# A change to a kernel

A Trainium2 kernel in raw Bass. Each change is traced through the code before it is run; then its result is given, and at the end why.

## The inputs

From the reference program:

~~~python
D_MODEL = 1024
BATCH = 1
SEQ = 512
DEPTH = 1
D_CONV = D_MODEL // 2
CONV_W = 3
D_RWKV = D_MODEL // 2
HEAD_SIZE = 64
N_HEADS = D_RWKV // HEAD_SIZE
DECAY_LORA = 64
ICLR_LORA = 64
GATE_LORA = 128
GN_EPS = 64e-5
D_FF = 2816
RMS_EPS = 1e-6
COLS_A = 3 * D_CONV
COLS_B = 3 * D_RWKV + DECAY_LORA + ICLR_LORA + GATE_LORA
COLS_G = 2 * D_MODEL
COLS_IN = COLS_A + COLS_B + COLS_G
SPLIT_B = [D_RWKV, 2 * D_RWKV, 3 * D_RWKV, 3 * D_RWKV + DECAY_LORA, 3 * D_RWKV + DECAY_LORA + ICLR_LORA]
_first_inputs = first_inputs
_narrow_inputs = first_inputs
DEPTH_2 = 2
GRID_W = 64
MIX_WIDTH = 2 * D_MODEL
FOURIER_WIDTH = MIX_WIDTH // 2
N_FOURIER_GROUPS = 4
FOURIER_GROUP = FOURIER_WIDTH // N_FOURIER_GROUPS
ATTN_WIDTH = MIX_WIDTH - FOURIER_WIDTH
HEAD_DIM = 128
N_Q_HEADS = ATTN_WIDTH // HEAD_DIM
N_KV_HEADS = 2
Q_PER_KV = N_Q_HEADS // N_KV_HEADS
KV_WIDTH = N_KV_HEADS * HEAD_DIM
Q_BLOCK = 128
ROPE_THETA = 10000.0
ROPE_AXIS_DIM = HEAD_DIM // 2
N_RNN_BLOCKS = 16
def setup_inputs(seed=0):
    out = dict(first_inputs(seed))
    for name, value in second_inputs(seed + 1).items():
        if name != "x":
            out[name + "_2"] = value
    return out
def setup_inputs(seed=0):
    import zlib
    import numpy as np
    out = dict(_drawn_inputs(seed))
    spreads = {}
    factors = {'even_norm_2': 8.0,
     'even_w_in_2': 5.885,
     'fourier_w_2': 5.977,
     'q_gain_2': 8.0,
     'k_gain_2': 8.0,
     'even_w_out_2': 5.898,
     'odd_norm_2': 64.0,
     'odd_w_in_2': 26.776,
     'conv_w_2': 27.6,
     'conv_b_2': 64.0,
     'gate_a_w_2': 64.0,
     'gate_a_b_2': 64.0,
     'gate_x_w_2': 60.144,
     'gate_x_b_2': 64.0,
     'rglru_lambda_2': 64.0,
     'odd_w_out_2': 26.592,
     'final_norm_2': 8.091}
    for name, (base, spread) in spreads.items():
        noise = np.random.default_rng([zlib.crc32(name.encode()), seed]).standard_normal(out[name].shape)
        drawn = base * np.exp(spread * noise) if base else spread * noise
        out[name] = __import__('jax').numpy.asarray(drawn.astype(out[name].dtype))
    for name, factor in factors.items():
        out[name] = (out[name] * factor).astype(out[name].dtype)
    return out
~~~

## The kernel

This version passes the check below. Parts that the changes do not touch are left out, as marked.

~~~python
from contextlib import ExitStack
import concourse.bass as bass
from concourse import mybir
ACT = mybir.ActivationFunctionType
ALU = mybir.AluOpType
AX_X = mybir.AxisListType.X
F32 = mybir.dt.float32
FR = mybir.dt.float32r
I32 = mybir.dt.int32
I8 = mybir.dt.int8
P = 128
T = 512
D = 1024
KD = D // P
KF = 2816 // P
BLK = 8
HEADS, HS = 8, 64
NJ = HEADS * HS // P
CH = 128
NCH = T // CH
EPS_RMS, EPS_GN = 1e-6, 64e-5
LEVELS = 7
QT = T // P
NRB = 16
INV_SQRT_E = 0.6065306597126334
COLS = {}
# ... lines 27 to 36 left out
NCOLS = _at
N_UP, N_DOWN = 2 * KF, KF
N_MIX, N_CONV, N_GATES, N_MERGE, N_WO = 14, 12, 16, 8, 8
K0, R0, V0 = 2, 6, 10
V_BANKS = (5, 6, 0, 1)
BONUS, ROOTS = (4, 5, 6, 3), (2, 3, 6, 7)
GATES = 4
N_PAIR, N_QK, N_HALF, N_RNN = 16, 10, 8, 32
NBLOCKS = 2 * (N_UP + N_DOWN) + N_MIX + N_CONV + N_GATES + N_MERGE + N_WO + N_PAIR + N_QK + 2 + 8 + 2 * N_HALF + N_RNN + 16
def col(par, name, i=0, n=1):
    return par[:, bass.ds(COLS[name] + i, n)]
def tile(buf, i):
    return buf[:, bass.ds(i, 1), :].rearrange("p a t -> p (a t)")
class Chain:
    def __init__(self, eng, sem):
        self.eng, self.sem, self.base, self.k, self.at = eng, sem, 0, 0, None
    def link(self, ins):
        ins.then_inc(self.sem, 1)
        self.k += 1
        self.eng.wait_ge(self.sem, self.base + self.k if self.at is None else self.at + (self.base + self.k))
    def enter(self, i, per):
        self.base, self.k, self.per, self.at = self.base + self.k, 0, per, i * per
    def leave(self, trips):
        assert self.k == self.per, (self.k, self.per)
        self.base, self.k, self.at = self.base + trips * self.per, 0, None
def program(nc, gate_store, xT, wstream, params, mats, masks, lora, gup, rope, dft_c, dft_s, fw, fw_mid, rgates, outT):
    with ExitStack() as ctx:
        def sb(name, shape, dt=F32, on=ctx):
            return on.enter_context(nc.sbuf_tensor(name, shape, dt))
        def sem(name):
            return ctx.enter_context(nc.semaphore(name))
        ps = ctx.enter_context(nc.psum_tensor("ps", [P, 8, T], F32))
# ... lines 69 to 72 left out
        par = sb("par", [P, NCOLS])
        mat = sb("mat", [P, 5, P])
        ones, bones, ident, perm, spread = (mat[:, k, :] for k in range(5))
        lev8 = sb("lev8", [P, LEVELS, 2, P], I8)
        tri8 = sb("tri8", [P, 4, P], I8)
        sq = sb("sq", [P, 2, T])
# ... lines 79 to 107 left out
            mix = sb("mix", [P, 14, T], F32, a)
            wd = sb("wd", [P, NJ, T], F32, a)
            kk = sb("kk", [P, NJ, T], F32, a)
# ... lines 111 to 116 left out
            dif = sb("dif", [P, 2, T], F32, a)
            kroot = sb("kroot", [P, NJ, T], F32, a)
        lora_s, gup_s = tok[:, 0, :], tok[:, 1, :]
# ... lines 120 to 169 left out
        v_chain = sem("vector_chain")
# ... lines 171 to 175 left out
        def x_at(k):
            return KD * (k - 1 if k < 5 else k)
        def h_at(k):
            return KD * (k if k < 3 else k - 1)
        ffn = [{q: sem(f"ffn{k}_{q}") for q in ("g", "u", "silu", "t", "hi", "hid")} for k in range(2)]
        mx_s = {q: sem(f"mixer_{q}") for q in (
            "small_loaded", "ya", "raw", "mix", "lora_in", "lora_mm", "lora_ev", "kk_sq", "kk_done", "kk_w", "gd", "gsig",
            "spilled_0", "spilled_1", "refilled_0", "refilled_1")}
# ... lines 184 to 227 left out
            def split(s):
                nc.gpsimd.tensor_scalar(w_hi[:, s, :], w_raw[:, s, :], 1.0, 0.0, ALU.mult, ALU.add).then_inc(w_hi_done, 1)
            def rest(s):
                nc.gpsimd.tensor_tensor(w_lo[:, s, :], w_raw[:, s, :], w_hi[:, s, :].bitcast(F32), ALU.subtract
                                        ).then_inc(w_split, 1)
# ... lines 233 to 246 left out
        def _(pe):
            mm = nc.tensor.matmul
            def mm3(out, s, k, hi, lo, start, stop, n=P):
                w = slice(k * n, (k + 1) * n)
                mm(out, w_hi[:, s, w], hi, start=start, stop=False)
                mm(out, w_hi[:, s, w], lo, start=False, stop=False)
                return mm(out, w_lo[:, s, w], hi, start=False, stop=stop)
            def dense(n, s, bank, hi, lo):
                pe.wait_ge(w_split, n + 1)
                for k in range(BLK):
                    last = mm3(ps[:, bank, :], s, k, hi[:, k, :], lo[:, k, :], k == 0, k == BLK - 1)
                last.then_inc(w_done, 1)
            def sum_squares(k):
                pe.wait_ge(nrm["acc"], (KD - 1) * (k + 1))
                mm(ps[:, 7, :], ones, root[:, 0, :], start=True, stop=True).then_inc(nrm["ss"], 1)
            def dense_third(n, sums):
                pe.wait_ge(w_split, n + 1)
                for k in range(BLK):
                    if k == BLK // 2:
                        sums()
                    last = mm3(ps[:, 2, :], 0, k, h_hi[:, k, :], h_lo[:, k, :], k == 0, k == BLK - 1)
                last.then_inc(w_done, 1)
            def dense_first(k, n):
                def high(s, m):
                    w = slice(m * P, (m + 1) * P)
                    mm(ps[:, s, :], w_hi[:, s, w], h_hi[:, m, :], start=(m == 0), stop=False)
                    mm(ps[:, s, :], w_lo[:, s, w], h_hi[:, m, :], start=False, stop=False)
                def low(s, m):
                    return mm(ps[:, s, :], w_hi[:, s, m * P:(m + 1) * P], h_lo[:, m, :], start=False, stop=(m == KD - 1))
# ... lines 276 to 288 left out
                last.then_inc(w_done, 1)
            def residual(name, nk, hi, lo, ready, base=0, free=(), between=None):
                def step(n, s, k, start, stop):
                    pe.wait_ge(ready, k + (base + 1))
                    pe.wait_ge(w_split, n + 1)
                    for m in range(KD):
                        last = mm3(ps[:, m, :], s, m, tile(hi, k), tile(lo, k), start, stop)
                        if stop and m < KD - 1:
                            last.then_inc(s_bank, 1)
                    last.then_inc(w_done, 1)
                f = first[name]
                if between is None:
                    for k in range(2):
                        step(f + k, k, k, k == 0, False)
                else:
                    for k in range(2):
                        pe.wait_ge(ready, k + (base + 1))
# ... lines 306 to 309 left out
                    for k in range(2):
# ... lines 311 to 313 left out
                        last.then_inc(w_done, 1)
                with pe.Fori(0, nk // 2 - 2) as i:
                    for s in range(2):
                        step(2 * i + (f + 2 + s), s, 2 * i + (2 + s), False, False)
                for k in range(nk - 2, nk):
                    step(f + k, k % 2, k, False, k == nk - 1)
            def ffn_up(k, name):
                q = ffn[k]
                f = first[name]
                dense_first(2 * k, f)
                dense_third(f + 2, lambda: sum_squares(2 * k))
                dense(f + 3, 1, 3, h_hi, h_lo)
                with pe.Fori(0, KF // 2 - 1) as i:
                    for s in range(4):
                        pe.wait_ge(q["u"] if s % 2 else q["g"], 2 * i + (s // 2 + 1))
                        dense(4 * i + (f + 4 + s), s % 2, s, h_hi, h_lo)
            pe.wait_ge(s_mat, 16)
            ffn_up(0, "up0")
            pe.wait_ge(ffn[0]["u"], KF)
            residual("down0", KF, hid_hi, hid_lo, ffn[0]["hid"])
            f = first["mix"]
            dense_first(1, f)
            dense_third(f + 2, lambda: sum_squares(1))
            dense(f + 3, 1, 3, h_hi, h_lo)
            for s in range(2):
                pe.wait_ge(mx_s["raw"], s + 1)
                dense(f + 4 + s, s, s, h_hi, h_lo)
            with pe.Fori(0, N_MIX // 2 - 3) as i:
                for s in range(2):
                    pe.wait_ge(mx_s["raw"], 2 * i + (s + 5))
                    dense(2 * i + (f + 6 + s), s, s, h_hi, h_lo)
            pe.wait_ge(mx_s["small_loaded"], 32)
            pe.wait_ge(mx_s["lora_in"], 3)
            pe.wait_ge(nrm["root"], 2)
            for n in range(4 * NJ):
                kind, j = n // NJ, n % NJ
                w = slice(j * P, (j + 1) * P)
                if kind == 2:
                    pe.wait_ge(mx_s["kk_sq"], j + 1)
                if n >= 6:
                    pe.wait_ge(mx_s["lora_ev"], n - 5)
                a, b = ((lora_s[0:64, w], sq[0:64, 0, :]), (lora_s[64:128, w], tmp[64:128, 0, :]),
                        (bones, dif[:, j % 2, :]), (gup_s[:, w], sq[:, 1, :]))[kind]
                mm(ps[:, 2 + n % 6, :], a, b, start=True, stop=True).then_inc(mx_s["lora_mm"], 1)
            f = first["conv"]
            pe.wait_ge(mx_s["raw"], N_MIX)
            for n in range(N_CONV):
                if n == 2:
                    pe.wait_ge(mx_s["lora_ev"], 4 * NJ)
                if n >= 6 and n % 3 == 0:
                    pe.wait_ge(mx_s["ya"], n // 3 - 1)
                dense(f + n, n % 2, n % 6, h_hi, h_lo)
            f = first["gates"]
            def dense_part(n, s, bank, half):
                if half == 0:
                    pe.wait_ge(w_split, n + 1)
                for k in range(4 * half, 4 * half + 4):
                    last = mm3(ps[:, bank, :], s, k, h_hi[:, k, :], h_lo[:, k, :], k == 0, k == BLK - 1)
                if half == 1:
                    last.then_inc(w_done, 1)
            def chunk(c):
                pe.wait_ge(rw["ops"], c + 1)
                pe.wait_ge(rw["vc"], c + 1)
                for q, src in enumerate((bc, kc_, root)):
                    for j in range(NJ):
                        w = slice(j * P, (j + 1) * P)
                        a = src[:, j, :] if q < 2 else root[:, 0, w]
                        last = nc.tensor.transpose(ps[:, q, w], a, ident)
                    last.then_inc(rw["tr"], 1)
                for h in range(HEADS):
                    j, p0 = h // 2, HS * (h % 2)
                    pp = slice(p0, p0 + HS)
                    bank = 4 + h % 4
                    if h >= 4:
                        pe.wait_ge(rw["sc"], HEADS * c + (h - 3))
                    mm(ps[:, bank, 0:256], bc[pp, j, :], ar[pp, j, :, :].rearrange("p a t -> p (a t)"), start=True, stop=True)
# ... lines 390 to 397 left out
                for l in range(LEVELS):
                    for g in range(2):
                        if l >= 1:
                            pe.wait_ge(rw["xx"], 4 * LEVELS * c + (4 * (l - 1) + 2 * g + 2))
                        for h in range(4 * g, 4 * g + 4):
                            last = mm(ps[:, g, (h % 4) * P:(h % 4 + 1) * P], scores[:, h, 0, :],
                                      xx[:, h, 0, :] if l else ident, start=True, stop=True)
                        last.then_inc(rw["t1mm"], 1)
                    if l == 0:
# ... lines 407 to 451 left out
                if type(c) is int:
                    pe.wait_ge(rw["y"], 2 * NCH)
                    for j in range(NJ):
                        mm(ps[:, j, :], bones, wd[:, j, :], start=True, stop=True).then_inc(po["mean"], 1)
                    pe.wait_ge(rw["s"], NCH + 1)
                    for j in range(NJ):
                        pe.wait_ge(po["rk"], j + 1)
                        if j == NJ - 1:
                            pe.wait_ge(po["yc"], NJ)
                        mm(ps[:, BONUS[j], :], bones, mix[:, K0 + j, :], start=True, stop=True).then_inc(po["bonus"], 1)
                    for j in range(NJ):
                        pe.wait_ge(po["sq"], j + 1)
# ... lines 464 to 473 left out
            def merge_a(n, s):
                pe.wait_ge(w_split, n + 1)
                for k in range(NJ):
                    mm3(ps[:, 4 * s, :], s, k, ya_hi[:, k, :], ya_lo[:, k, :], k == 0, k == NJ - 1)
            def merge_b(s, ready=None):
                for k in range(NJ):
                    if ready is not None:
                        pe.wait_ge(ready, k + 1)
                    last = mm3(ps[:, 4 * s + 1, :], s, NJ + k, yb_hi[:, k, :], yb_lo[:, k, :], k == 0, k == NJ - 1)
                last.then_inc(w_done, 1)
            def merge(n, s):
                merge_a(n, s)
                merge_b(s)
# ... lines 487 to 507 left out
            def pairs(name, ls, gs, behind_norm):
# ... lines 509 to 517 left out
                with pe.Fori(0, 3) as i:
                    for s in range(4):
                        pe.wait_ge(gs if s % 2 else ls, 2 * i + (s // 2 + 1))
                        dense(4 * i + (f + 4 + s), s % 2, s, h_hi, h_lo)
            pairs("pair0", ev["l0"], ev["g0"], True)
# ... lines 523 to 525 left out
            def channels(g):
                for t in range(QT):
                    if g >= 1:
                        pe.wait_ge(ev["chan"], QT * (g - 1) + t + 1)
                    for k in range(2):
                        last = mm(ps[:, t, 0:257], left[:, 2 * g + k, t * P:(t + 1) * P], dftc[:, k, :],
                                  start=(k == 0), stop=(k == 1))
                    last.then_inc(ev["chmm"], 1)
            def tokens(g):
                pe.wait_ge(ev["chan"], QT * (g + 1))
                if g >= 1:
                    pe.wait_ge(ev["fmix"], g)
                for part in range(2):
                    for t in range(QT):
                        last = mm(ps[:, 4, :], chan[:, t, P * part:P * part + P], dfts[:, part * QT + t, :],
                                  start=(part == 0 and t == 0), stop=(part == 1 and t == QT - 1))
                last.then_inc(ev["sqmm"], 1)
            def mixed(g):
                pe.wait_ge(ev["fmix"], g + 1)
                for e in range(2):
                    if g >= 1:
                        pe.wait_ge(ev["t"], 2 * g - 1 + e)
                    mm(ps[:, 6 + e, :], fws[:, (2 * g) * 2 + e, :], fmix[:, g, 0:T], start=True, stop=False)
                    mm(ps[:, 6 + e, :], fws[:, (2 * g + 1) * 2 + e, :], fmix[:, g, T:0:-1], start=False, stop=False)
                    mm(ps[:, 6 + e, :], fw128[0:4, 2 * g + e, :], ymid[0:4, :], start=False, stop=True
                       ).then_inc(ev["fwmm"], 1)
# ... lines 552 to 568 left out
            def project(n, s):
                if type(n) is not int or n >= 2:
                    pe.wait_ge(at["raw"], n - 1)
                dense(n + f, s, s, h_hi, h_lo)
            def sum_head(u):
                pe.wait_ge(at["sq"], u + 1)
                if type(u) is not int or u >= 1:
                    pe.wait_ge(at["root"], u)
                mm(ps[:, 2, :], ones, sq[:, 0, :], start=True, stop=True).then_inc(at["ssmm"], 1)
            def swap_halves(u, s):
                pe.wait_ge(at["qn"], u + 1)
                if type(u) is not int or u >= 1:
                    pe.wait_ge(at["qk"], u)
                mm(ps[:, 3, :], perm, qn[:, s, :], start=True, stop=True).then_inc(at["rot"], 1)
# ... lines 583 to 590 left out
            for t in range(QT):
                last = nc.tensor.transpose(ps[:, 4, t * P:(t + 1) * P], rinv[:, 0, t * P:(t + 1) * P], ident)
            last.then_inc(ev["col"], 1)
            f = first["v"]
            pe.wait_ge(at["raw"], 10)
# ... lines 596 to 609 left out
            def score(v, g):
                pe.wait_ge(at["qr"], v + 1)
                if type(v) is not int or v >= 1:
                    pe.wait_ge(at["exp"], QT * v)
                for t in range(QT):
                    mm(ps[:, 4 + t, :], qr[:, g, t * P:(t + 1) * P], left[:, g, :], start=True, stop=True).then_inc(at["smm"], 1)
            def head_gate(v, s, bank=3):
                if type(v) is not int or v >= 1:
                    pe.wait_ge(at["ag"], v)
                dense(v + first["ag"], s, bank, h_hi, h_lo)
            def turn(v, g):
                for t in range(QT):
                    pe.wait_ge(at["prob"], QT * v + (t + 1))
                    if type(v) is not int or QT * v + t >= 2:
                        pe.wait_ge(at["pt"], QT * v + (t - 1))
                    for k in range(QT):
                        last = nc.tensor.transpose(ps[:, t % 2, k * P:(k + 1) * P], prob[:, g, t, k * P:(k + 1) * P], ident)
                    last.then_inc(at["tr"], 1)
            def weigh(v, g):
                pe.wait_ge(at["pt"], QT * v + QT)
                if type(v) is not int or v >= 1:
                    pe.wait_ge(at["t"], v)
                for t in range(QT):
                    last = mm(ps[:, 2, :], vt[:, t, g * P:(g + 1) * P], probT[:, t, :], start=(t == 0), stop=(t == QT - 1))
                last.then_inc(at["pv"], 1)
            def head(v, g):
                score(v, g)
                head_gate(v, g)
                turn(v - 1, 1 - g)
                weigh(v - 1, 1 - g)
# ... lines 640 to 651 left out
            def last_head(k):
                if k == 0:
                    turn(7, 1)
                else:
                    weigh(7, 1)
                    pe.wait_ge(at["t"], HEADS)
            residual("eo1", KD, z_hi, z_lo, at["z"], free=(3, 4, 5, 6, 7), between=last_head)
            f = first["rnn"]
            def gates(b, s):
                pe.wait_ge(rg[f"w{s}"], 8 * b + (16 - 8 * s))
                pe.wait_ge(rg["xc"], b + 1)
                if type(b) is not int or b >= 1:
                    pe.wait_ge(rg["ri"], 4 * b)
                for k in range(4):
                    last = mm(ps[:, 4 + k, :], rg_w[:, s, k, :], xc[:, s, :], start=True, stop=True)
                last.then_inc(rg["gmm"], 1)
# ... lines 668 to 690 left out
            def last_gates(k):
                if k == 0:
                    gates(NRB - 1, 1)
                else:
                    pe.wait_ge(rg["ri"], 4 * NRB)
                    pe.wait_ge(rg["g"], NRB)
# ... lines 697 to 699 left out
        def _(act):
            A = nc.scalar.activation
            own = Chain(act, a_chain)
            def norm(k, where, g=None):
                def x_stands(m):
                    if k > 0:
                        act.wait_ge(nrm["x"], x_at(k) + m + 1)
                    elif m % 2 == 0:
                        act.wait_ge(s_x[m // 2], 16)
                        act.wait_ge(s_par, 16)
                if where == "h":
                    for m in range(KD):
                        x_stands(m)
                        A(h_hi[:, m, :], x[:, m, :], ACT.Copy, scale=col(par, g, m)).then_inc(nrm["hi"], 1)
                for m in range(KD):
                    if where != "h":
# ... lines 716 to 719 left out
                act.wait_ge(nrm["ss"], k + 1)
                A(root[:, 0, :], ps[:, 7, :], ACT.Sqrt, bias=col(par, "eps_rms"), scale=1.0 / D).then_inc(nrm["root"], 1)
            def two_norms():
                for m in range(KD):
                    act.wait_ge(nrm["x"], x_at(3) + m + 1)
                    A(h_hi[:, m, :], x[:, m, :], ACT.Copy, scale=gain2[:, m:m + 1]).then_inc(nrm["hi"], 1)
                for k in (3, 4):
                    for m in range(KD):
                        if k == 4 or m >= 2:
                            act.wait_ge(nrm["acc"], (KD - 1) * k + (max(1, m - 2) if m >= 2 else m - 1))
                        A(sq[:, m % 2, :], x[:, m, :], ACT.Square, scale=1.0 if k == 3 else col(par, "final_norm", m)
                          ).then_inc(nrm["sq"], 1)
                act.wait_ge(nrm["ss"], 4)
                A(tmp[:, 0, :], ps[:, 7, :], ACT.Sqrt, bias=col(par, "eps_rms"), scale=1.0 / D).then_inc(nrm["root"], 1)
                act.wait_ge(nrm["ss"], 5)
                A(root[:, 0, :], ps[:, 6, :], ACT.Sqrt, bias=eps2[:], scale=1.0 / D).then_inc(nrm["root"], 1)
            def ffn_up(k, name):
                q = ffn[k]
                with act.Fori(0, KF // 2) as i:
                    for s in range(2):
                        act.wait_ge(q["g"], 2 * i + (s + 1))
                        A(gate_s[:, s, :], gate_s[:, s, :], ACT.Silu).then_inc(q["silu"], 1)
                        act.wait_ge(q["t"], 2 * i + (s + 1))
                        act.sem_inc(s_act_pass, 1)
                        nc.scalar.copy(tile(hid_hi, 2 * i + s), hid_t[:, s, :]).then_inc(q["hi"], 1)
            act.wait_ge(rg["lexp"], 1)
            A(lam[:, 1, :], lam[:, 0, :], ACT.Exp, scale=-1.0).then_inc(rg["lexp"], 1)
            norm(0, "h", "ffn1_norm")
            ffn_up(0, "up0")
            act.wait_ge(w_done, first["mix"])
            act.dma_start(lora_s, lora).then_inc(mx_s["small_loaded"], 16)
            act.dma_start(gup_s, gup).then_inc(mx_s["small_loaded"], 16)
            norm(1, "h", "mix_norm")
            act.wait_ge(mx_s["mix"], 2)
            A(sq[0:64, 0, :], mix[0:64, 0, :], ACT.Tanh).then_inc(mx_s["lora_in"], 1)
            nc.scalar.copy(tmp[64:128, 0, :], mix[64:128, 0, :]).then_inc(mx_s["lora_in"], 1)
            A(sq[:, 1, :], mix[:, 1, :], ACT.Sigmoid).then_inc(mx_s["lora_in"], 1)
            for n in range(4 * NJ):
                kind, j = n // NJ, n % NJ
                act.wait_ge(mx_s["lora_mm"], n + 1)
                bank = ps[:, 2 + n % 6, :]
                if kind == 0:
                    A(wd[:, j, :], bank, ACT.Sigmoid, bias=col(par, "w0", j)).then_inc(mx_s["lora_ev"], 1)
                elif kind == 1:
                    A(bb[:, j, :], bank, ACT.Sigmoid, bias=col(par, "a0", j)).then_inc(mx_s["lora_ev"], 1)
                elif kind == 2:
                    A(kroot[:, j, :], bank, ACT.Sqrt).then_inc(mx_s["lora_ev"], 1)
                else:
                    nc.scalar.copy(gg[:, j, :], bank).then_inc(mx_s["lora_ev"], 1)
            act.wait_ge(mx_s["lora_ev"], NJ)
            for j in range(NJ):
                A(wd[:, j, :], wd[:, j, :], ACT.Exp, scale=-INV_SQRT_E).then_inc(mx_s["kk_w"], 1)
            def chunk_inputs(c):
                if type(c) is not int or c >= 1:
                    act.wait_ge(rw["umm"], c)
                nc.scalar.copy(root[:, 0, :].rearrange("p (j t) -> p j t", j=NJ),
                               mix[:, V0:V0 + NJ, bass.ds(c * CH, CH)]).then_inc(rw["vc"], 1)
                if type(c) is int and c == 0:
                    act.wait_ge(mx_s["ya"], NJ)
                for h in range(HEADS):
                    for z in range(2):
                        last = nc.scalar.copy(xx[:, h, z, :], ident)
                last.then_inc(rw["reset"], 1)
            def gate_tile(c, n):
                act.wait_ge(mx_s["gd"], GATES * c + (n + 1))
                A(mix[:, n % 2, :], mix[:, n % 2, :], ACT.Sigmoid).then_inc(mx_s["gsig"], 1)
                act.wait_ge(mx_s["gsig"], GATES * c + (n + 1))
                act.dma_start(gate_store[bass.ds(GATES * c + n, 1)].rearrange("a p t -> p (a t)"), mix[:, n % 2, :]
                              ).then_inc(mx_s[f"spilled_{n % 2}"], 16)
            def chunk(c, follows=True):
                for q in range(3):
                    act.wait_ge(rw["tr"], 3 * c + (q + 1))
                    nc.scalar.copy(tok[:, q, :], ps[:, q, :]).then_inc(rw["tok"], 1)
                for l in range(1, LEVELS):
                    for g in range(2):
                        act.wait_ge(rw["t1mm"], 2 * LEVELS * c + (2 * l + g + 1))
                        nc.scalar.copy(t1[:, 4 * g:4 * g + 4, :].rearrange("p h t -> p (h t)"), ps[:, g, :]).then_inc(rw["t1"], 1)
                    if l == 1:
                        gate_tile(c, 0)
                act.wait_ge(rw["rhsmm"], c + 1)
                rhs = sq[:, 0, :].rearrange("p (j e v) -> p e j v", j=NJ, e=2)
                for e in range(2):
                    last = nc.scalar.copy(rhs[:, e], ps[:, 2 + e, 0:256].rearrange("p (j v) -> p j v", j=NJ))
                last.then_inc(rw["rhs"], 1)
                act.wait_ge(rw["umm"], c + 1)
                nc.scalar.copy(sq[:, 1, :], ps[:, 0, :]).then_inc(rw["u"], 1)
                gate_tile(c, 1)
                if follows:
                    chunk_inputs(c + 1)
                gate_tile(c, 2)
                if not follows:
                    for j in range(NJ):
                        act.wait_ge(po["yc"], j + 1)
                        A(kk[:, j, :], wd[:, j, :], ACT.Square).then_inc(po["sq"], 1)
                    act.wait_ge(rw["s"], NCH + 1)
                    for s in range(2):
# ... lines 816 to 820 left out
                    act.wait_ge(po["var"], 1)
                    A(bb[:, 0, :], ps[:, 0, :], ACT.Sqrt, bias=col(par, "eps_gn"), scale=1.0 / HS).then_inc(po["root"], 1)
                gate_tile(c, 3)
            chunk_inputs(0)
            with act.Fori(0, NCH - 1) as c:
                chunk(c)
            chunk(NCH - 1, follows=False)
# ... lines 828 to 832 left out
            def merge(m, s, more):
                act.wait_ge(po["mg_t"], m + 1)
                act.sem_inc(s_act_pass, 1)
                nc.scalar.copy(tile(mg_hi, m), mt[:, s, 1, :]).then_inc(po["mg_hi"], 1)
                if more:
                    act.dma_start(sga[:, s], gate_store[bass.ds(2 * m + 4, 2)].rearrange("a p t -> p a t")
                                  ).then_inc(mx_s[f"refilled_{s}"], 16)
            with act.Fori(0, KD // 2 - 1) as i:
                for s in range(2):
                    merge(2 * i + s, s, True)
# ... lines 843 to 852 left out
            def pairs(gs, rs):
                with act.Fori(0, 4) as i:
                    for s in range(2):
                        act.wait_ge(gs, 2 * i + (s + 1))
                        act.sem_inc(s_act_pass, 1)
                        A(tile(right, 2 * i + s), tile(right, 2 * i + s), ACT.Silu).then_inc(rs, 1)
# ... lines 859 to 872 left out
            def square_head(u):
                if type(u) is not int or u >= 1:
                    act.wait_ge(at["ssmm"], u)
                act.wait_ge(at["raw"], u + 1)
                act.sem_inc(s_act_pass, 1)
                A(sq[:, 0, :], tile(left, u), ACT.Square).then_inc(at["sq"], 1)
            def root_head(u):
                act.wait_ge(at["ssmm"], u + 1)
                if type(u) is not int or u >= 1:
                    act.wait_ge(at["qn"], u)
                A(root[:, 0, :], ps[:, 2, :], ACT.Sqrt, bias=col(par, "eps_rms"), scale=1.0 / P).then_inc(at["root"], 1)
            square_head(0)
            with act.Fori(0, 9) as i:
# ... lines 886 to 888 left out
            def copy_turned(v):
                if type(v) is not int or v >= 1:
                    act.wait_ge(at["pv"], v)
                for t in range(QT):
                    act.wait_ge(at["tr"], QT * v + (t + 1))
                    nc.scalar.copy(probT[:, :, t * P:(t + 1) * P], ps[:, t % 2, :].rearrange("p (k t) -> p k t", k=QT)
                                   ).then_inc(at["pt"], 1)
            def z_part(v):
                act.wait_ge(at["t"], v + 1)
                act.sem_inc(s_act_pass, 1)
                nc.scalar.copy(tile(z_hi, v), tmp[:, 1, :]).then_inc(at["hi"], 1)
            def exps(v, g):
                if type(v) is not int or v >= 2:
                    act.wait_ge(at["tr"], QT * v - QT)
                for t in range(QT):
                    act.wait_ge(at["max"], QT * v + (t + 1))
                    A(prob[:, g, t, :], ps[:, 4 + t, :], ACT.Exp, bias=mx[:, 16 * g + t:16 * g + t + 1], scale=P ** -0.5,
                      accum_out=mx[:, 16 * g + 4 + t:16 * g + 5 + t]).then_inc(at["exp"], 1)
            def silu(v, g):
                act.wait_ge(at["ag"], v + 1)
                A(right[:, g, :], right[:, g, :], ACT.Silu).then_inc(at["silu"], 1)
            def head(v, g):
                exps(v, g)
                copy_turned(v - 1)
                z_part(v - 1)
                silu(v, g)
# ... lines 915 to 926 left out
            def block_gates(b, s, acquire):
                act.wait_ge(rg["gmm"], b + 1)
                if acquire:
                    act.wait_ge(rg["y"], b - 1)
                for k in range(4):
                    name, d = ("gate_a_b_2", "gate_x_b_2")[k % 2], k // 2
                    A(ri[:, s, k, :], ps[:, 4 + k, :], ACT.Sigmoid, bias=col(par, name, b + 16 * d)).then_inc(rg["ri"], 1)
                act.dma_start(rg_w[:, s], rgates[bass.ds(b + 2, 1)].rearrange("a p k q -> p (a k) q")
                              ).then_inc(rg[f"w{s}"], 16)
# ... lines 936 to 953 left out
            def pair_values(b):
                for s in range(2):
                    act.wait_ge(rg["t"], b + (s + 1))
                    act.sem_inc(s_act_pass, 1)
                    nc.scalar.copy(tile(y_hi, b + s), th[:, s, 1, :]).then_inc(rg["hi"], 1)
# ... lines 959 to 971 left out
        def _(dve):
            V = nc.vector
            own = Chain(dve, v_chain)
            def norm(k, where, g):
                if where == "h":
                    for m in range(KD):
                        dve.wait_ge(nrm["hi"], h_at(k) + m + 1)
                        rest_of_h(m, g)
                sum_up(k)
                if where != "h":
                    done = s_out_t if where == "out" else nrm["x"]
                    for m in range(KD):
                        V.scalar_tensor_tensor(out=x[:, m, :], in0=x[:, m, :], scalar=col(par, g, m),
                                               in1=rinv[:, 0, :], op0=ALU.mult, op1=ALU.mult).then_inc(done, 1)
            def rest_of_h(m, g):
                V.scalar_tensor_tensor(out=h_lo[:, m, :], in0=x[:, m, :],
                                       scalar=gain2[:, m:m + 1] if g == "gain2" else col(par, g, m),
                                       in1=h_hi[:, m, :].bitcast(F32), op0=ALU.mult, op1=ALU.subtract
                                       ).then_inc(nrm["h"], 1)
            def sum_up(k):
                sum_tiles(k)
                dve.wait_ge(nrm["root"], k + 1)
                own.link(V.reciprocal(rinv[:, 0, :], root[:, 0, :]))
            def sum_tiles(k):
                for m in range(1, KD):
                    dve.wait_ge(nrm["sq"], KD * k + m + 1)
                    if m >= 2:
                        dve.wait_ge(nrm["acc"], (KD - 1) * k + m - 1)
                    V.tensor_tensor(root[:, 0, :], sq[:, 0, :] if m == 1 else root[:, 0, :], sq[:, m % 2, :], ALU.add
                                    ).then_inc(nrm["acc"], 1)
            def sum_both():
                sum_tiles(3)
                dve.wait_ge(nrm["acc"], (KD - 1) * 4)
                dve.wait_ge(nrm["sq"], KD * 4 + 1)
                own.link(V.scalar_tensor_tensor(out=tmp[:, 1, :], in0=root[:, 0, :], scalar=EPS_RMS, in1=sq[:, 0, :],
                                                op0=ALU.mult, op1=ALU.add))
                for m in range(1, KD):
                    dve.wait_ge(nrm["sq"], KD * 4 + m + 1)
                    dve.wait_ge(nrm["acc"], (KD - 1) * 4 + m - 1)
                    V.tensor_tensor(tmp[:, 1, :], tmp[:, 1, :], sq[:, m % 2, :], ALU.add).then_inc(nrm["acc"], 1)
                dve.wait_ge(nrm["root"], 5)
                own.link(V.reciprocal(rinv[:, 0, :], root[:, 0, :]))
            def finish_norm_3():
                dve.wait_ge(nrm["root"], 4)
                own.link(V.reciprocal(tmp[:, 0, :], tmp[:, 0, :]))
                for m in range(KD):
                    V.scalar_tensor_tensor(out=x[:, m, :], in0=x[:, m, :], scalar=col(par, "final_norm", m),
                                           in1=tmp[:, 0, :], op0=ALU.mult, op1=ALU.mult).then_inc(nrm["x"], 1)
                dve.wait_ge(nrm["x"], x_at(4) + KD)
            def divided(out, bank):
                return V.tensor_tensor(out, ps[:, bank, :], rinv[:, 0, :], ALU.mult)
            def ffn_up(k, name):
                q, f = ffn[k], first[name]
                with dve.Fori(0, KF // 2) as i:
                    own.enter(i, 0)
                    for s in range(2):
# ... lines 1028 to 1038 left out
                        dve.wait_ge(q["hid"], m + 1)
                    own.leave(0)
            BANKS = {1: 0, 2: 1, 3: 2, 5: 3, 6: 4, 7: 5}
            def add_to_x(k, until, scale, g=None):
                for m in range(KD):
                    if m < KD - 1:
                        dve.wait_ge(s_bank, (KD - 1) * BANKS[k] + m + 1)
                    else:
                        dve.wait_ge(w_done, until)
                    V.scalar_tensor_tensor(out=x[:, m, :], in0=ps[:, m, :], scalar=scale, in1=x[:, m, :],
                                           op0=ALU.mult, op1=ALU.add).then_inc(nrm["x"], 1)
                if g is not None:
                    for m in range(KD):
                        n = {3: 4, 6: 5}.get(k, k)
# ... lines 1053 to 1055 left out
            lm = par[:, COLS["rglru_lambda_2"]:COLS["rglru_lambda_2"] + 32]
            own.link(V.tensor_scalar(lam[:, 0, :], lm, -1.0, None, ALU.mult))
            own.link(V.tensor_tensor(lam[:, 0, :], lam[:, 0, :], lm, ALU.max))
            dve.sem_inc(rg["lexp"], 1)
            dve.wait_ge(rg["lexp"], 2)
            own.link(V.tensor_scalar(lam[:, 2, :], lam[:, 1, :], 2.0, None, ALU.add))
            own.link(V.reciprocal(lam[:, 2, :], lam[:, 2, :]))
            own.link(V.tensor_tensor(lam[:, 2, :], lam[:, 2, :], lam[:, 1, :], ALU.mult))
            own.link(V.tensor_tensor(lam[:, 3, :], lam[:, 2, :], lam[:, 2, :], ALU.mult))
            own.link(V.tensor_scalar(lam[:, 4, :], lam[:, 3, :], 1.0 / 17, 1.0 / 15, ALU.mult, ALU.add))
            for k in (13, 11, 9, 7, 5, 3, 1):
                own.link(V.tensor_tensor(lam[:, 4, :], lam[:, 4, :], lam[:, 3, :], ALU.mult))
                own.link(V.tensor_scalar(lam[:, 4, :], lam[:, 4, :], 1.0 / k, None, ALU.add))
            own.link(V.tensor_tensor(lam[:, 4, :], lam[:, 4, :], lam[:, 2, :], ALU.mult))
            own.link(V.tensor_scalar(lam[:, 5, :], lm, -1.0, 0.0, ALU.mult, ALU.max))
            own.link(V.scalar_tensor_tensor(out=lam[:, 5, :], in0=lam[:, 4, :], scalar=2.0, in1=lam[:, 5, :],
                                            op0=ALU.mult, op1=ALU.add))
            own.link(V.tensor_scalar(lam[:, 5, :], lam[:, 5, :], 8.0, None, ALU.mult))
            for q in range(4):
                dve.wait_ge(s_x[q], 16)
            norm(0, "h", "ffn1_norm")
            V.tensor_tensor(gain2[:], col(par, "final_norm", 0, KD), col(par, "even_norm_2", 0, KD), ALU.mult)
            own.link(V.tensor_tensor(eps2[:], col(par, "eps_rms"), col(par, "eps_rms"), ALU.mult))
            dve.wait_ge(s_masks, 16)
            V.tensor_copy(lev8[:].rearrange("p a b c -> p (a b c)"), m32[:, 0:LEVELS * 2 * P])
            own.link(V.tensor_copy(tri8[:].rearrange("p a b -> p (a b)"), m32[:, LEVELS * 2 * P:]))
            ffn_up(0, "up0")
            add_to_x(1, first["mix"], 0.5, "mix_norm")
            sum_up(1)
            own.link(V.memset(padc[:, :, 0:2], 0.0))
            own.link(V.memset(padm[:, :, 0:1], 0.0))
            f = first["mix"]
            def shifted(m, s, bank):
                dve.wait_ge(w_done, m + (f + 1))
                divided(padm[:, s, 1:T + 1], bank).then_inc(mx_s["raw"], 1)
                dve.wait_ge(mx_s["raw"], m + 1)
                own.link(V.tensor_tensor(dif[:, s, :], padm[:, s, 0:T], padm[:, s, 1:T + 1], ALU.subtract))
                own.link(V.scalar_tensor_tensor(out=tile(mix, m), in0=dif[:, s, :],
                                                scalar=col(par, "mu_b", m), in1=padm[:, s, 1:T + 1],
                                                op0=ALU.mult, op1=ALU.add))
                dve.sem_inc(mx_s["mix"], 1)
            for m in range(4):
                shifted(m, m % 2, m)
            with dve.Fori(0, N_MIX // 2 - 2) as i:
                own.enter(i, 4)
                for s in range(2):
                    shifted(2 * i + (4 + s), s, s)
            own.leave(N_MIX // 2 - 2)
            for j in range(NJ):
                s = j % 2
                own.link(V.tensor_scalar(kk[:, j, :], mix[:, K0 + j, :], col(par, "k_k", j), None, ALU.mult))
                if j >= 2:
                    dve.wait_ge(mx_s["lora_mm"], 2 * NJ + j - 1)
                V.tensor_tensor(dif[:, s, :], kk[:, j, :], kk[:, j, :], ALU.mult).then_inc(mx_s["kk_sq"], 1)
            for j in range(NJ):
                s = j % 2
                dve.wait_ge(mx_s["lora_ev"], NJ + j + 1)
                own.link(V.tensor_scalar(csb[:, s, :], bb[:, j, :], 1.0, col(par, "k_a", j), ALU.subtract, ALU.mult))
                own.link(V.scalar_tensor_tensor(out=mix[:, K0 + j, :], in0=csb[:, s, :], scalar=1.0,
                                                in1=mix[:, K0 + j, :], op0=ALU.add, op1=ALU.mult))
            for j in range(NJ):
                s = j % 2
                dve.wait_ge(mx_s["lora_ev"], 2 * NJ + j + 1)
                own.link(V.tensor_scalar(csb[:, s, :], kroot[:, j, :], 1e-12, None, ALU.max))
                own.link(V.reciprocal(csb[:, s, :], csb[:, s, :]))
                own.link(V.tensor_tensor(kk[:, j, :], kk[:, j, :], csb[:, s, :], ALU.mult))
                own.link(V.scalar_tensor_tensor(out=bb[:, j, :], in0=kk[:, j, :], scalar=-1.0, in1=bb[:, j, :],
                                                op0=ALU.mult, op1=ALU.mult))
            dve.wait_ge(mx_s["kk_w"], NJ)
            dve.wait_ge(mx_s["lora_mm"], 4 * NJ)
            own.link(V.memset(st[:], 0.0))
            own.link(V.memset(pe_[:], 1.0))
            dve.sem_inc(rw["s"], 1)
            def decays(c):
                tt = bass.ds(c * CH, CH)
                for j in range(NJ):
                    own.link(V.tensor_tensor_scan(pe_[:, j, 1:CH + 1], wd[:, j, tt], wd[:, j, tt], 1.0, ALU.mult, ALU.bypass))
                own.link(V.reciprocal(rmid[:], pe_[:, :, 64:65]))
                own.link(V.tensor_tensor(pn[:], pe_[:], rmid[:].broadcast_to([P, NJ, CH + 1]), ALU.mult))
                pinv = tmp[:, 0, :].rearrange("p (j t) -> p j t", j=NJ)
                own.link(V.reciprocal(pinv, pn[:, :, 1:CH + 1]))
                own.link(V.tensor_tensor(bc[:], bb[:, :, tt], pinv, ALU.mult))
                own.link(V.tensor_tensor(kc_[:], mix[:, K0:K0 + NJ, tt], pinv, ALU.mult))
            def operands(c):
                tt = bass.ds(c * CH, CH)
                own.link(V.tensor_tensor(st0[:], st[:], pe_[:, :, 64:65].broadcast_to([P, NJ, HS]), ALU.mult))
                own.link(V.tensor_tensor(ar[:, :, 0, :], kk[:, :, tt], pn[:, :, 0:CH], ALU.mult))
                V.tensor_tensor(ar[:, :, 1, :], mix[:, R0:R0 + NJ, tt], pn[:, :, 1:CH + 1], ALU.mult).then_inc(rw["ops"], 1)
            def gate_tile(c, n, bank):
                if type(c) is not int or c >= 1 or n >= 2:
                    dve.wait_ge(mx_s[f"spilled_{n % 2}"], 32 * c + 16 * (n // 2))
                dve.wait_ge(w_done, GATES * c + (first["gates"] + n + 1))
                divided(mix[:, n % 2, :], bank).then_inc(mx_s["gd"], 1)
            def chunk(c, follows=True):
                tt = bass.ds(c * CH, CH)
# ... lines 1151 to 1166 left out
                for l in range(1, LEVELS):
                    for hp in range(4):
                        dve.wait_ge(rw["xmm"], 4 * (LEVELS - 1) * c + (4 * l + hp - 3))
                        dve.sem_inc(s_pass, 1)
                        z = slice(0 if l < LEVELS - 1 else 1, 2)
                        n = z.stop - z.start
                        m = lev8[:, l, z].rearrange("p a t -> p (a t)").rearrange("p (b t) -> p b t", b=1)
# ... lines 1174 to 1177 left out
                gate_tile(c, 1, 1)
                own.link(V.tensor_scalar(pend[:], pn[:, :, CH:CH + 1], 1.0, None, ALU.mult))
                if follows:
                    decays(c + 1)
                dve.wait_ge(rw["ysmm"], c + 1)
                for e in range(2):
                    pp = slice(64 * e, 64 * e + 64)
                    V.tensor_scalar(wd[pp, :, tt], ps[pp, 4 + e, :].rearrange("p (j t) -> p j t", j=NJ), 1.0, None, ALU.mult
                                    ).then_inc(rw["y"], 1)
                own.link(V.tensor_tensor(st0[:], st0[:], ps[:, 6, 0:256].rearrange("p (j v) -> p j v", j=NJ), ALU.add))
# ... lines 1188 to 1191 left out
                else:
                    for j in range(NJ):
                        V.scalar_tensor_tensor(out=mix[:, K0 + j, :], in0=mix[:, R0 + j, :], scalar=col(par, "r_k", j),
                                               in1=mix[:, K0 + j, :], op0=ALU.mult, op1=ALU.mult).then_inc(po["rk"], 1)
                gate_tile(c, 2, 7)
                if not follows:
# ... lines 1198 to 1245 left out
            for j in range(NJ + 1):
                if j < NJ:
                    dve.wait_ge(po["bc"], j + 1)
                    own.link(V.tensor_tensor(wd[:, j, :], wd[:, j, :], ps[:, ROOTS[j], :], ALU.mult))
                    V.tensor_tensor(wd[:, j, :], wd[:, j, :], mix[:, V0 + j, :], ALU.add).then_inc(po["t"], 1)
                if j >= 1:
                    dve.wait_ge(po["hi"], j)
# ... lines 1253 to 1273 left out
            def pairs(name, ls, gs):
                f = first[name]
                with dve.Fori(0, 4) as i:
                    for s in range(2):
                        dve.wait_ge(w_done, 4 * i + (f + 2 * s + 1))
                        divided(tile(left, 2 * i + s), 2 * s).then_inc(ls, 1)
                        dve.wait_ge(w_done, 4 * i + (f + 2 * s + 2))
                        divided(tile(right, 2 * i + s), 2 * s + 1).then_inc(gs, 1)
# ... lines 1282 to 1302 left out
            def raw_head(n, s):
                dve.wait_ge(w_done, n + (f + 1))
                divided(tile(left, n), s).then_inc(at["raw"], 1)
            def scale_head(u, s, gain):
                dve.wait_ge(at["root"], u + 1)
                own.link(V.reciprocal(sq[:, 1, :], root[:, 0, :]))
                V.scalar_tensor_tensor(out=qn[:, s, :], in0=tile(left, u), scalar=gain, in1=sq[:, 1, :],
                                       op0=ALU.mult, op1=ALU.mult).then_inc(at["qn"], 1)
            def rotate(u, s):
                dve.wait_ge(at["rot"], u + 1)
                own.link(V.tensor_tensor(tmp[:, 0, :], ps[:, 3, :], rope_s[:, 1, :], ALU.mult))
                own.link(V.tensor_tensor(qn[:, s, :], qn[:, s, :], rope_s[:, 0, :], ALU.mult))
                V.tensor_tensor(tile(left, u), qn[:, s, :], tmp[:, 0, :], ALU.add).then_inc(at["qk"], 1)
                dve.wait_ge(at["qk"], u + 1)
# ... lines 1317 to 1335 left out
            rotate(8, 0)
            dve.wait_ge(ev["col"], 1)
            own.link(V.tensor_copy(mx[:, 32:36], ps[:, 4, ::P]))
            dve.wait_ge(w_done, first["v"] + 2)
            for t, bank in enumerate(V_BANKS):
                V.tensor_scalar(vt[:, t, :], ps[:, bank, 0:256], mx[:, 32 + t:33 + t], None, ALU.mult).then_inc(ev["v"], 1)
            def fix_head(v, g):
                if type(v) is not int or v >= 2:
                    dve.wait_ge(at["smm"], QT * v - QT)
                V.tensor_scalar(qr[:, g, :], tile(left, v + 2), 1.0, None, ALU.mult).then_inc(at["qr"], 1)
            def soften(v, g, follows=True):
                o = 16 * g
# ... lines 1348 to 1359 left out
            def gate(v, g, bank=3):
                dve.wait_ge(w_done, v + (first["ag"] + 1))
                divided(right[:, g, :], bank).then_inc(at["ag"], 1)
            def z_part(v, g):
                dve.wait_ge(at["pv"], v + 1)
                dve.wait_ge(at["silu"], v + 1)
                V.tensor_tensor(tmp[:, 1, :], ps[:, 2, :], right[:, g, :], ALU.mult).then_inc(at["t"], 1)
                dve.wait_ge(at["hi"], v + 1)
                V.tensor_tensor(tile(z_lo, v), tmp[:, 1, :], tile(z_hi, v).bitcast(F32), ALU.subtract
                                ).then_inc(at["z"], 1)
                dve.wait_ge(at["z"], v + 1)
            def head(v, g, follows=True):
                soften(v, g, follows)
                gate(v, g)
                z_part(v - 1, 1 - g)
# ... lines 1375 to 1404 left out
            def gate(n, b, s):
                dve.wait_ge(w_done, n + (s + 3))
                divided(sgate[:, s, :], 2 + s).then_inc(rg["g"], 1)
            def rates(b, s):
                dve.wait_ge(rg["ri"], 4 * b + 4)
                for d in range(2):
                    V.tensor_scalar(ri[:, s, 2 * d, :], ri[:, s, 2 * d, :], lam[:, 5, bass.ds(b + 16 * d, 1)], None, ALU.mult
                                    ).then_inc(rg["nla"], 1)
                    own.link(V.tensor_tensor(ri[:, s, 2 * d + 1, :], ri[:, s, 2 * d + 1, :], xc[:, s, :], ALU.mult))
# ... lines 1414 to 1434 left out
            def rests(b):
                for s in range(2):
                    dve.wait_ge(rg["hi"], b + (s + 1))
                    V.tensor_tensor(tile(y_lo, b + s), th[:, s, 1, :], tile(y_hi, b + s).bitcast(F32), ALU.subtract
                                    ).then_inc(rg["z"], 1)
# ... lines 1440 to 1459 left out
MIX_ORDER = [12, 13, 4, 5, 6, 7, 0, 1, 2, 3, 8, 9, 10, 11]
def weight_stream(w):
    import numpy as np
    def by_output(m, cols):
        k = m.shape[0] // 128
        return m[:, cols].reshape(k, 128, -1, 128).transpose(2, 1, 0, 3)
    def by_input(m):
        return m.reshape(m.shape[0] // 128, 128, 8, 128)
    def turns(*parts):
        return np.stack(parts, 1).reshape(-1, 128, 8, 128)
# ... lines 1470 to 1502 left out
    bones = np.kron(np.eye(2), np.ones((64, 64)))
# ... lines 1504 to 1525 left out
    sq = 2 * np.pi * np.outer(np.arange(512), np.arange(512)) / 512
# ... lines 1527 to 1531 left out
def kernel(**inputs):
# ... lines 1533 to 1536 left out
    par = np.zeros((NCOLS, 128), np.float32)
# ... lines 1538 to 1572 left out
    for name, a in arrays.items():
        feed[name] = np.ascontiguousarray(a)
        aps.append(nc.dram_tensor(name, a.shape, mb.dt.from_np(a.dtype), kind="ExternalInput").ap())
    aps.append(nc.dram_tensor("outT", (128, 8, 512), mb.dt.float32, kind="ExternalOutput").ap())
    gate_store = nc.dram_tensor("gate_store", (N_GATES, 128, 512), mb.dt.float32, kind="Internal").ap()
# ... lines 1578 to 1581 left out
~~~

## The check

Each version is built for the chip and then run in the instruction-level simulator with its race detector on. The run must end, and the outputs must be finite and agree with the reference within bounds. A version can fail by a data race, a semaphore race, a deadlock, NaN or inf, wrong values, a read of memory that it has not written, or a refusal by the build. The simulator fills memory that was never written with NaN and refuses most reads of bytes that still belong to an earlier tile.

## Change 1, to the kernel above

~~~diff
--- before.py
+++ after.py
@@ -353,7 +353,7 @@
                 if n >= 6:
                     pe.wait_ge(mx_s["lora_ev"], n - 5)
                 a, b = ((lora_s[0:64, w], sq[0:64, 0, :]), (lora_s[64:128, w], tmp[64:128, 0, :]),
-                        (bones, dif[:, j % 2, :]), (gup_s[:, w], sq[:, 1, :]))[kind]
+                        (bones, kroot[:, j, :]), (gup_s[:, w], sq[:, 1, :]))[kind]
                 mm(ps[:, 2 + n % 6, :], a, b, start=True, stop=True).then_inc(mx_s["lora_mm"], 1)
             f = first["conv"]
             pe.wait_ge(mx_s["raw"], N_MIX)
@@ -772,6 +772,8 @@
             def chunk_inputs(c):
                 if type(c) is not int or c >= 1:
                     act.wait_ge(rw["umm"], c)
+                else:
+                    act.wait_ge(mx_s["mix"], N_MIX)
                 nc.scalar.copy(root[:, 0, :].rearrange("p (j t) -> p j t", j=NJ),
                                mix[:, V0:V0 + NJ, bass.ds(c * CH, CH)]).then_inc(rw["vc"], 1)
                 if type(c) is int and c == 0:
@@ -1094,19 +1096,19 @@
                                                 scalar=col(par, "mu_b", m), in1=padm[:, s, 1:T + 1],
                                                 op0=ALU.mult, op1=ALU.add))
                 dve.sem_inc(mx_s["mix"], 1)
-            for m in range(4):
-                shifted(m, m % 2, m)
-            with dve.Fori(0, N_MIX // 2 - 2) as i:
+            def kk_squares(j):
+                own.link(V.tensor_scalar(kk[:, j, :], mix[:, K0 + j, :], col(par, "k_k", j), None, ALU.mult))
+                V.tensor_tensor(kroot[:, j, :], kk[:, j, :], kk[:, j, :], ALU.mult).then_inc(mx_s["kk_sq"], 1)
+            for m in range(6):
+                shifted(m, m % 2, m if m < 4 else m % 2)
+                if m in (3, 5):
+                    for j in range(m - 3, m - 1):
+                        kk_squares(j)
+            with dve.Fori(0, N_MIX // 2 - 3) as i:
                 own.enter(i, 4)
                 for s in range(2):
-                    shifted(2 * i + (4 + s), s, s)
-            own.leave(N_MIX // 2 - 2)
-            for j in range(NJ):
-                s = j % 2
-                own.link(V.tensor_scalar(kk[:, j, :], mix[:, K0 + j, :], col(par, "k_k", j), None, ALU.mult))
-                if j >= 2:
-                    dve.wait_ge(mx_s["lora_mm"], 2 * NJ + j - 1)
-                V.tensor_tensor(dif[:, s, :], kk[:, j, :], kk[:, j, :], ALU.mult).then_inc(mx_s["kk_sq"], 1)
+                    shifted(2 * i + (6 + s), s, s)
+            own.leave(N_MIX // 2 - 3)
             for j in range(NJ):
                 s = j % 2
                 dve.wait_ge(mx_s["lora_ev"], NJ + j + 1)
~~~

### Trace

1. The hunks, in order.
   - PE lora loop, kind 2: the moving operand changes from `dif[:, j % 2, :]` to `kroot[:, j, :]`; banks stay `2 + n % 6`.
   - ACT `chunk_inputs`: for `c` equal to the int 0, a new wait `mx_s["mix"] >= N_MIX` stands before the copy of `mix[:, V0:V0+NJ, ...]` into `root`.
   - DVE: the squares become `kk_squares(j)`, which writes `kk` and `kroot` and increments `kk_sq`. They move in among the shifted tiles. Six tiles are unrolled instead of four, the Fori runs one trip fewer, and the old loop after it disappears along with its wait on `lora_mm`.

2. Kind-2 operand. `kroot` is `sb("kroot", [P, NJ, T], F32, a)`, so `kroot[:, j, :]` is [128, 512] F32, the same shape and type as the old `dif` slice. The matmul reads SBUF and writes one 2 KiB bank, so the operand is legal. The old form put four squares in two slots; the new one has a slot per j.

3. Who fills `kroot[:, j]` before PE reads it? `V.tensor_tensor(kroot[:, j, :], kk[:, j, :], kk[:, j, :], ALU.mult).then_inc(mx_s["kk_sq"], 1)` does, and PE waits `kk_sq >= j + 1`. The increments come from DVE in order j = 0, 1, 2, 3, since m=3 gives `range(0, 2)` and m=5 gives `range(2, 4)`. The Trainium skill's PSUM page describes the VectorE queue as strict FIFO, and between successive squares stand linked instructions with waits. Four increments meet waits 1 to 4.

4. `kroot` is now both the matmul's input and the place of ACT's square root. Could ACT overwrite a slot while PE reads it? ACT waits `mx_s["lora_mm"], n + 1`, and for kind 2, n = 8 + j, that count comes from completion of the very matmul that read `kroot[:, j]`. The DVE write is ordered ahead of ACT's write by `kk_sq`, then the matmul, then `lora_mm`. DVE later reads `kroot[:, j]` after `lora_ev >= 2 * NJ + j + 1`, that is 9 + j, the increment of the Sqrt itself. The in-place use closes.

5. First writer earlier in time: `kroot` was first written by ACT in the lora phase and is now written by DVE after tile 3. Scope `a` may reuse bytes of earlier phases; its placement is left out. Before any shifted tile DVE has passed `add_to_x(1, first["mix"], ...)`, whose last tile waits `w_done >= first["mix"]`, so all matmuls of `down0` have completed. `mix` is written from tile 0 under the same wait. Feed-forward reads by ACT precede those matmuls through the `hid` counts. Nothing printed reads these bytes after that point.

6. Are the inputs of `kk_squares` ready? K0 = 2. At m=3, j = 0, 1 read `mix` tiles 2, 3, and both shifts have been linked. At m=5, j = 2, 3 read tiles 4, 5, again already linked. `kk[:, j]` is linked before the square reads it twice. The in-place change of `mix[:, K0 + j]` to the mixed key comes in the later loop on DVE, after the linked read. Tile indices are right.

7. Banks and counts for shifted tiles. Unrolled: m = 0..3 use banks 0..3, m = 4, 5 use `m % 2` = 0, 1, slots s = 0, 1. PE issues `dense(f + 4 + s, s, s, ...)` after `raw >= s + 1`: banks 0, 1 again. Fori, 14 // 2 - 3 = 4 trips: first trip tiles 6, 7; a middle trip i = 2 tiles 10, 11; last i = 3 tiles 12, 13; banks s. PE's loop has the same `f + 6 + s` and 4 trips. `raw` and `mix` reach 6 + 8 = 14 = N_MIX.

8. Chain accounting. Each `shifted` has two links, so two tiles give 4, matching `own.enter(i, 4)` and the assertion in `leave`. The links in `kk_squares` occur before the loop while `at` is None; `enter` folds `k` into `base`. `own.leave(N_MIX // 2 - 3)` matches the 4 trips. No count goes astray.

9. Deadlock from moving the squares? `kk_squares` has no wait beyond its link, and PE's dense tiles 4 to 13 wait only on `raw` and `w_split`. PE finds `kk_sq` filled by the time of n = 8. DVE's first wait on lora work, `lora_ev >= NJ + j + 1`, comes after all 14 tiles. No cycle.

10. The removed wait `lora_mm >= 2 * NJ + j - 1` protected reuse of `dif` slots while PE read them. PE no longer reads `dif`; within DVE each shift's `dif` is written and consumed under links. That reason is gone with the reader.

11. What else depended on `kk_sq` coming after all tiles? Formerly kind 2 implied all of `mix` was finished.
   - PE's lora loop follows dense tiles 12, 13, which waited `raw` up to 2·3 + 1 + 5 = 12, so DVE's reads of banks 2 and 3 (tiles 2, 3) are done; bank 7 has `nrm["root"] >= 2`. No collision there.
   - Conv's banks 0, 1 are guarded by `pe.wait_ge(mx_s["raw"], N_MIX)`, so tiles 12, 13 have left them.
   - ACT's kind 3 writes `gg` and the Exp rewrites `wd`; DVE touches only `dif`, `padm`, `mix` at that time.

12. The remaining dependant is ACT's copy of `mix` V0..V0+3, tiles 10 to 13. ACT could now get there while DVE still shifts tiles 12, 13. The new line `act.wait_ge(mx_s["mix"], N_MIX)` answers this: `dve.sem_inc(mx_s["mix"], 1)` follows a link that waits for the write's completion, so 14 means all tiles landed. Does the branch run? `chunk_inputs(0)` has int c = 0, so `else` is taken; inside the Fori `c + 1` is no int and takes `umm`. DVE reaches 14 without ACT's later work, so no hang.

13. `root` written by that copy: DVE's last read of it, the reciprocal in `sum_up(1)`, is linked before any tile, and PE's `sum_squares(1)` is behind ACT's `nrm["ss"]` wait. DVE's `memset` of `st` and `pe_` and `decays(0)` on `tmp` still wait `kk_w >= NJ` and `lora_mm >= 4 * NJ`, so PE's reads of `sq` and `tmp` have ended.

14. Weighing: no step left an unordered pair, a stray count or a changed value; the squares and sums are arithmetically the same. The riskiest new access is ACT's first copy of the V tiles without the old transitive order, closed by `act.wait_ge(mx_s["mix"], N_MIX)`; next is the early write to `kroot`, closed by `w_done >= first["mix"]`. The forecast is a pass.

Verdict before the run: it passes the check (chance of passing: 90 in 100).

### Result

The version passed the check.

## Why change 1 passed

A near version failed with a data race:

~~~text
RaceCondition: Single-core race (core 0)
READ(mix) without proper synchronization with prior op WRITE(mix) which is DVE instruction #203, but this READ is only synchronized with DVE instructions through #201.
[cut]
~~~

From that version to this one:

~~~diff
--- before.py
+++ after.py
@@ -773,4 +773,6 @@
                 if type(c) is not int or c >= 1:
                     act.wait_ge(rw["umm"], c)
+                else:
+                    act.wait_ge(mx_s["mix"], N_MIX)
                 nc.scalar.copy(root[:, 0, :].rearrange("p (j t) -> p j t", j=NJ),
                                mix[:, V0:V0 + NJ, bass.ds(c * CH, CH)]).then_inc(rw["vc"], 1)
~~~

The weak point is ACT's first copy of `mix[:, V0:V0 + NJ, ...]`, tiles 10 to 13, into `root`. In the old code the squares came after all the shifted tiles. PE's wait on `kk_sq`, then `lora_mm` and ACT's wait on it, therefore ordered that copy behind every shifted tile's write of `mix`.

With `kk_squares` called at m = 3 and m = 5, `kk_sq` proves only tiles up to 5. The other route, PE's last dense wait, 2·3 + 5 + 1 = 12 on `raw`, proves only that the `divided` write of tile 11 is complete. That increment precedes the `scalar_tensor_tensor` that writes `tile(mix, 11)`, so tiles 11, 12 and 13 were left open.

`act.wait_ge(mx_s["mix"], N_MIX)` closes this. `dve.sem_inc(mx_s["mix"], 1)` follows a linked write, so 14 means that all 14 tiles stand. `chunk_inputs(0)` takes the `else` branch, and DVE reaches 14 without the copy.

The near version differs only by those two lines. It failed with READ(mix) against WRITE(mix), DVE #203, synchronized only through #201. Likely that read is this copy and the write is the `mix` write of tile 11, two instructions after its `raw` write. The rule, that a read needs an order after the write it uses, comes from the message.

The trace in hindsight. The forecast was right. Step 12 decided it: it found the copy without its old order and the line that restores it. Its list of exposed tiles, 12 and 13, leaves out tile 11, whose `mix` write also follows the twelfth `raw` increment.

Step 11 is false in "DVE touches only `dif`, `padm`, `mix` at that time": during kind 3, n = 12 to 15, `lora_ev` can already let DVE into the later loops, which write `csb`, `kk` and `bb` and read `kroot`. Those loops touch neither `gg` nor `wd`, and they wait on `lora_ev` for `bb` and `kroot`, so the conclusion stands.

Step 5 rested partly on the left-out placement of scope `a`, and step 13 on a `decays(0)` call that is not printed. The pass settles both for the simulator's run; the chip was not run.

To carry over. When a producer's increment is moved earlier in its engine's order, list every reader on other engines that relied on it transitively for later writes, and check what the remaining semaphores prove: here a count of `raw` proves the `padm` write, not the `mix` write after it.
